# A change to a kernel

A Trainium2 kernel in raw Bass. Each change is traced through the code before it is run; then its result is given, and at the end why.

## The inputs

From the reference program:

~~~python
D_MODEL = 1024
BATCH = 1
SEQ = 512
DEPTH = 1
DEC_BATCH = 8
DEC_SEQ = 16
PAST_LEN = 1024
CHUNK = 64
CONV_W = 4
LRU_WIDTH = 1024
LRU_HEADS = 8
LRU_BLOCK = LRU_WIDTH // LRU_HEADS
LRU_C = 8.0
D_INNER = 2 * D_MODEL
SSD_HEAD_DIM = 64
SSD_HEADS = D_INNER // SSD_HEAD_DIM
SSD_GROUPS = 4
HEADS_PER_GROUP = SSD_HEADS // SSD_GROUPS
D_STATE = 128
SSD_CONV_DIM = D_INNER + 2 * SSD_GROUPS * D_STATE
N_BRANCH = 2
FFN_DIM = 2816
EPS = 1e-6
IN_COLS = 2 * LRU_WIDTH + D_INNER + SSD_CONV_DIM + SSD_HEADS + N_BRANCH * D_MODEL
kernel_name = 'hybrid_rglru_ssd_macaron_stream_step'
~~~

## The kernel

This version passes the check below. Parts that the changes do not touch are left out, as marked.

~~~python
from contextlib import ExitStack
import concourse.bass as bass
from concourse import mybir
F32 = mybir.dt.float32
F32R = mybir.dt.float32r
ACT = mybir.ActivationFunctionType
ALU = mybir.AluOpType
P = 128
D_MODEL = 1024
SEQ, DEC_B, DEC_L = 512, 8, 16
TOK = SEQ + DEC_B * DEC_L
HALF = TOK // 2
KT = D_MODEL // P
NT = TOK // P
FFN = 2816
FFN_GROUPS = [8, 8, 6]
HEADS, HD, NS = 32, 64, 128
GROUPS, HPG = 4, 8
# ... lines 19 to 22 left out
HIST = 3
BLOCKS, BLOCK = TOK // DEC_L, HIST + DEC_L
LAST = SEQ // DEC_L - 1
TAIL = HIST * (1 + DEC_B)
# ... lines 27 to 33 stand in the diff
U_DT, O_DT = U_FFN1 + FFN_UNITS, O_FFN1 + FFN_UNITS
U_GL, O_GL = U_DT + 1, O_DT + 1
U_LRU, O_LRU = U_GL + 1, O_GL + 1
# ... lines 37 to 51 left out
GATE_AFTER = 2
# ... lines 53 to 59 left out
        before, beside, behind, beside_last, middle, late = FILL[g]
# ... lines 61 to 75 left out
U_AT, O_AT = {("gl", 0): U_GL}, {("gl", 0): O_GL}
U_OUT, O_OUT = U_GRP, O_GRP
for name, units, outs in mixer_order():
    U_AT[name], O_AT[name] = U_OUT, O_OUT
    U_OUT, O_OUT = U_OUT + units, O_OUT + outs
U_FFN2, O_FFN2 = U_OUT + KT, O_OUT + KT
U_END, O_FIN = U_FFN2 + FFN_UNITS, O_FFN2 + FFN_UNITS
TAIL_OUTS = 2
STACK = 4
TAIL_DMAS = 4 * STACK + 2
NORM_AT = 2
GBUF_AT = {name: n for n, name in enumerate(
# ... lines 88 to 90 left out
V_LCW, V_BR, V_BI, V_LAM, V_NF1, V_NMIX, V_NF2, V_SNG, V_BG = (128 + x for x in (0, 32, 40, 48, 56, 64, 72, 80, 96))
V_NFIN = 128 + 112
V_SET1, V_END = 120, 248
SQG = PAIRS + 1
SQ_X, SQ_MIX, SQ_GRP, SQ_FFN2, SQ_FIN = 0, NT, NT + KT, NT + KT + GROUPS * SQG, NT + 2 * KT + GROUPS * SQG
# ... lines 96 to 110 left out
N_PARAMS, N_CONST = 25, 17
SEMAPHORES = """const x_half xin0 xin1 xin2 xin3 xin4 params w_in0 w_in1 w_hi_done w_lo_done out_ready out_free
sq_clear sq_done sq_part sq_added sq_summed ln_ready rs_act rs_step xn_done xh_done xl_done raw_v ff_th ff_s ff_hi ff_lo start_v start_a g1_in w_part0 w_part1 w_part2 w_part_hi w_part_lo g1_mm g1_cp hist_mm vec_mm
# ... lines 114 to 119 stand in the diff
def stacked(rows, c):
    return rows.rearrange("r (j c n) -> c r j n", c=STACK, n=P)[c]
def halves(ap):
    return ap.rearrange("p (h c) -> p h c", h=2)
def sampled(ap):
    return ap.rearrange("p (b c) -> p b c", b=DEC_B)
def layer(nc, x_prompt, x_sample, state_lru_conv, state_lru_h, state_ssd_conv, state_ssd_h,
# ... lines 127 to 133 left out
    with ctx:
        def sb(stack, name, shape, dt=F32):
            return stack.enter_context(nc.sbuf_tensor(name, shape, dt))
# ... lines 137 to 142 left out
        resid = sb(ctx, "resid", [P, KT, TOK])
        with ExitStack() as lru:
            yl_hi = sb(lru, "yl_hi", [P, KT, TOK], F32R)
        with ExitStack() as over:
            acc_ssd = sb(over, "acc_ssd", [P, KT, TOK])
# ... lines 148 to 153 stand in the diff
        w_hi = sb(ctx, "w_hi", [P, 2, KT, P], F32R)
        w_lo = sb(ctx, "w_lo", [P, 2, KT, P], F32R)
        ident = sb(ctx, "ident", [P, P])
        ones = sb(ctx, "ones", [P, P])
        le_mask = sb(ctx, "le_mask", [P, 2, P])
# ... lines 159 to 168 left out
        h_tail = sb(ctx, "h_tail", [P, 1 + DEC_B, KT])
        head_row = sb(ctx, "head_row", [P, 3, HEADS])
        eps_col = sb(ctx, "eps_col", [P, 1])
# ... lines 172 to 177 stand in the diff
        g1 = sb(ctx, "g1", [P, KT])
        with ExitStack() as sc:
            x_rows = sb(sc, "x_rows", [P, NT, D_MODEL])
        act_hi = sb(ctx, "act_hi", [P, KT, TOK], F32R)
        act_lo = sb(ctx, "act_lo", [P, KT, TOK], F32R)
        with ExitStack() as sc:
# ... lines 184 to 188 left out
            ff_t = sb(sc, "ff_t", [P, TOK])
            ff_a = sb(sc, "ff_a", [P, TOK])
            ff_g = sb(sc, "ff_g", [P, TOK])
            ff_h = sb(sc, "ff_h", [P, TOK])
            with ExitStack() as first:
                hist_rows = sb(first, "hist_rows", [STACK * DEC_B * HIST, CONV_TILES // STACK, P])
# ... lines 195 to 200 stand in the diff
        mix = ExitStack()
        ext = sb(mix, "ext", [P, BLOCKS, BLOCK])
# ... lines 203 to 220 left out
        with ExitStack() as sc:
# ... lines 222 to 234 left out
            after = sb(sc, "after", [P, HPG, P])
# ... lines 236 to 241 left out
        pu = [ctx.enter_context(nc.psum_tensor(f"pu{i}", [P, 2, 512], F32)) for i in range(2)]
        pn = [ctx.enter_context(nc.psum_tensor(f"pn{i}", [P, 2, 512], F32)) for i in range(2)]
# ... lines 244 to 252 left out
        def v(col, n=1):
            return vec[:, bass.ds(col, n)]
# ... lines 255 to 261 left out
        h_src = state_ssd_h[0].rearrange("b (q two) p n -> q (two p) b n", two=2)
        h_dst = ssd_h_s[0].rearrange("b (q two) p n -> q (two p) b n", two=2)
# ... lines 264 to 271 stand in the diff
            def load(k, base, per, i, src, nk=KT, wide=False):
                side = (base + k) % 2
                if not (isinstance(i, int) and base + per * i + k < 2):
                    sp.wait_ge(s["w_lo_done"], per * i + (base + k - 1))
                dst = w_raw[:, side, 0:nk, :]
                if wide:
                    dst = w_raw[:, side, :, :].rearrange("p (k two) c -> p k (two c)", two=2)
                sp.dma_start(dst, src).then_inc(s[f"w_in{side}"], 16)
            def cols(w, c, k0=0, nk=KT, width=P):
# ... lines 281 to 290 stand in the diff
                    tile0 += n
            for t in range(NT):
                src = x_prompt[0, t * P:(t + 1) * P, :] if t < NT - 1 else x_sample.rearrange("b l d -> (b l) d")
                sp.dma_start(x_rows[:, t, :], src).then_inc(s[f"xin{t}"], 16)
            for c in range(4):
                sp.dma_start(w_raw[:, 0, 2 * c:2 * c + 2, :], cols(ffn1_w_up[0], 0, 2 * c, 2)).then_inc(
# ... lines 297 to 350 left out
        def _(pool):
# ... lines 352 to 491 left out
            def load_merge(m):
                last = GBUF_AT["gl", KT - 1] if m == KT - 2 else max(n for name, n in GBUF_AT.items() if name[1] == m)
# ... lines 494 to 506 left out
            for c in range(STACK):
                last, rest = slice(c * TAIL, c * TAIL + HIST), slice(c * TAIL + HIST, (c + 1) * TAIL)
# ... lines 509 to 517 left out
        def _(pe):
# ... lines 519 to 534 left out
            def unit(ub, ob, per_u, per_o, i, hi, lo, nk=KT, ready=None, amid=None):
                pe.wait_ge(s["w_lo_done"], i * per_u + (ub + 1))
                open_out(i * per_o + ob)
                products(out(ob), ub % 2, [(t, t) for t in range(nk)], hi, lo, ready, amid)
# ... lines 539 to 541 left out
                    ins = pe.matmul(pn[0][:, h, 0:HALF], ones[:, :], rvar[:, h * HALF:(h + 1) * HALF],
                                    start=True, stop=True)
                ins.then_inc(s["sq_summed"], 1)
# ... lines 545 to 560 stand in the diff
                    with pe.Fori(0, KT // 2 - (1 if last else 0)) as i:
                        for k in range(2):
                            unit(ud + k, od + k, 2, 2, i, mid_hi, mid_lo, n, ready=hidden if k == 0 else None)
# ... lines 564 to 569 stand in the diff
                    ins = pe.matmul(fin_sums[:, t:t + 1], rvar[:, t * P:(t + 1) * P], ones[:, 0:1], start=True, stop=True)
                ins.then_inc(s["fin_sum"], 1)
            def last_unit(u, o, hi, lo, nk):
                pe.wait_ge(s["w_lo_done"], u + 1)
# ... lines 574 to 585 left out
            def first_unit():
                open_out(O_FFN1)
                dst = out(O_FFN1)
# ... lines 589 to 598 left out
            def first_rows():
                pe.wait_ge(s["params"], 16 * N_PARAMS)
                pe.wait_ge(s["g1_cp"], 1)
                n = STACK * DEC_B * HIST
                for j in range(CONV_TILES // STACK):
                    ins = pe.transpose(pn[1][:, j // 4, (j % 4) * n:(j % 4 + 1) * n],
                                       hist_rows[:, j, :], ident[0:n, 0:n])
                ins.then_inc(s["hist_mm"], 1)
                pe.wait_ge(s["rs_act"], 1)
                pe.wait_ge(s["rs_step"], 1)
                pe.transpose(pn[0][:, 0, 0:P], vec_rows[:, 0, :], ident[:, :]).then_inc(s["gates_mm"], 1)
                pe.transpose(pn[0][:, 0, P:P + V_SET1], vec_rows[0:V_SET1, 1, :], ident[0:V_SET1, 0:V_SET1])
                n = DEC_B * KT
                pe.transpose(pn[0][:, 1, 0:n], h0_rows[:, :], ident[0:n, 0:n]).then_inc(s["vec_mm"], 1)
# ... lines 613 to 848 left out
        def _(act):
            def cut_weights(u, per, i):
                side = u % 2
                act.wait_ge(s[f"w_in{side}"], i * (8 * per) + 16 * (u // 2 + 1))
                act.activation(w_hi[:, side, :, :], w_raw[:, side, :, :], ACT.Copy).then_inc(s["w_hi_done"], 1)
# ... lines 854 to 856 left out
            def square_tile(sq, side, src, dst=None):
                if not (isinstance(sq, int) and sq < 2):
                    act.wait_ge(s["sq_added"], sq - 1)
                act.activation(dst or squares[:, side, 0:src.shape[1]], src, ACT.Square).then_inc(s["sq_done"], 1)
            def norm_rstd(n, scale, tmp=rtmp[:, :], between=None):
# ... lines 862 to 869 left out
                act.activation(rstd[:, :], tmp, ACT.Exp, scale=-0.5).then_inc(s["rs_act"], 1)
            def norm_cut(k):
                act.wait_ge(s["xn_done"], XN_MIX + k + 1)
# ... lines 873 to 879 stand in the diff
                        act.activation(ff_t[:, :], ff_g[:, :], ACT.Tanh, scale=0.5).then_inc(s["ff_th"], 1)
# ... lines 881 to 907 stand in the diff
                        act.wait_ge(s["out_free"], od + k + 1)
                        square_tile(SQ_FIN + k, 0, resid[:, k, :])
                        act.activation(x_gain[:, k, :], resid[:, k, :], ACT.Copy, scale=v(V_NFIN + k)).then_inc(s["fin_g"], 1)
                        act.wait_ge(s["sq_added"], SQ_FIN + KT - 2)
                        for h in range(2):
                            part = slice(h * HALF, (h + 1) * HALF)
# ... lines 914 to 916 left out
                                token_root(0)
                                act.wait_ge(s["out_free"], O_FIN)
# ... lines 919 to 924 stand in the diff
                act.activation(fin[:, 2, cols], fin[:, 1, cols], ACT.Sqrt).then_inc(s["fin_a"], 1)
            act.dma_start(g1_rows[:, :], norm_ffn1_g[0].rearrange("(k p) -> k p", p=P)).then_inc(s["g1_in"], 16)
            def cut_part(c):
                act.wait_ge(s[f"w_part{c}" if c < 3 else "w_in0"], 16)
                act.activation(w_hi[:, 0, 2 * c:2 * c + 2, :], w_raw[:, 0, 2 * c:2 * c + 2, :], ACT.Copy).then_inc(
# ... lines 930 to 948 left out
            def lru_decay():
                lam = vec[:, V_LAM:V_LAM + KT]
                act.wait_ge(s["start_v"], 1)
                act.activation(lam_t[:, 0, :], lam, ACT.Abs).then_inc(s["start_a"], 1)
                act.wait_ge(s["start_a"], 1)
                act.activation(lam_t[:, 1, :], lam_t[:, 0, :], ACT.Exp, scale=-1.0).then_inc(s["start_a"], 1)
                act.wait_ge(s["start_v"], 2)
                act.activation(lam_t[:, 3, :], lam_t[:, 2, :], ACT.Ln).then_inc(s["start_a"], 1)
# ... lines 957 to 966 left out
            def to_ext(o, n, dst, w, bias):
                pair = pu[o % 2][:, :, 0:HALF].rearrange("p h (b c) -> p h b c", c=DEC_L)
# ... lines 969 to 1239 left out
            with act.Fori(0, KT // 2) as i:
                for k in range(2):
# ... lines 1242 to 1244 left out
                    act.activation(feature_tile(x_hi, i * 2 + k), feature_tile(resid, i * 2 + k), ACT.Copy,
                                   scale=v(i * 2 + (V_NF2 + k))).then_inc(s["xh_done"], 1)
            ffn(U_FFN2, O_FFN2, 22, 2 + GROUPS, act_hi, True)
            def rows_out(t, banks):
                act.wait_ge(s["out_ready"], O_FIN + t + 1)
                act.wait_ge(s["fin_v"], 5 if t < 2 else 10)
                act.activation(y_out[:, t, 0:banks * 512].rearrange("p (b c) -> p b c", b=banks), fin_at[t][:, 0:banks, :], ACT.Copy,
                               scale=fin[:, 5, t:t + 1]).then_inc(s["y_a"], 1)
# ... lines 1253 to 1258 left out
        def _(dve):
            def stt(dst, a, scalar, b, op0, op1):
                return dve.scalar_tensor_tensor(out=dst, in0=a, scalar=scalar, in1=b, op0=op0, op1=op1)
            def cut_weights(u, per, i):
                side = u % 2
                dve.wait_ge(s["w_hi_done"], i * per + (u + 1))
                dve.tensor_tensor(w_lo[:, side, :, :], w_raw[:, side, :, :], w_hi[:, side, :, :].bitcast(F32),
                                  ALU.subtract).then_inc(s["w_lo_done"], 1)
# ... lines 1267 to 1277 left out
            def norm_scale(n, scale, t=rtmp[:, :], between=None, amid=None):
                var, r = rvar[:, :], rstd[:, :]
                def step(j, ins):
# ... lines 1281 to 1292 left out
            def norm_tile(k):
# ... lines 1294 to 1296 left out
                stt(squares[:, k % 2, :], resid[:, k, :], v(V_NMIX + k), rstd[:, :], ALU.mult, ALU.mult).then_inc(s["xn_done"], 1)
            def norm_rest(k):
                dve.wait_ge(s["xh_done"], XH_MIX + (k + 1))
                dve.tensor_tensor(act_lo[:, k, :], squares[:, k % 2, :], act_hi[:, k, :].bitcast(F32),
                                  ALU.subtract).then_inc(s["xl_done"], 1)
            def scale_raw(o):
                dve.wait_ge(s["out_ready"], o + 1)
                dve.tensor_tensor(out(o), out(o), halves(rstd[:, :]), ALU.mult).then_inc(s["raw_v"], 1)
# ... lines 1305 to 1312 stand in the diff
                            cut_weights(uu + 2, 2, i)
                        dve.wait_ge(s["ff_th"], i + (cc + 1))
# ... lines 1315 to 1333 stand in the diff
                        r = halves(feature_tile(resid, i * 2 + k))
                        stt(r, out(od + k), 0.25, r, ALU.mult, ALU.add).then_inc(s["out_free"], 1)
                        if gi == len(FFN_GROUPS) - 1:
                            add_square(i * 2 + ((SQ_FIN if final else SQ_MIX) + k), k)
                            if not final:
# ... lines 1339 to 1349 stand in the diff
                            part = slice(h * HALF, (h + 1) * HALF)
                            r = resid[:, KT - 1, part]
                            if h == 0:
                                dve.wait_ge(s["fin_half"], 1)
                                stt(r, out(O_FIN - 1)[:, h, :], 0.25, r, ALU.mult, ALU.add).then_inc(s["fin_r"], 1)
                            else:
                                token_scale(0)
                                dve.wait_ge(s["out_ready"], O_FIN)
                                stt(r, out(O_FIN - 1)[:, h, :], 0.25, r, ALU.mult, ALU.add).then_inc(s["out_free"], 1)
# ... lines 1359 to 1364 stand in the diff
                chained("fin_v", 5 * part, dve.tensor_scalar(fin[:, 1, cols], fin_sums[:, cols], 1.0 / D_MODEL, EPS, ALU.mult, ALU.add), 1)
            def token_scale(part):
                f = [fin[:, k, (slice(0, 2), slice(2, NT))[part]] for k in range(6)]
                dve.wait_ge(s["fin_a"], part + 1)
# ... lines 1369 to 1372 left out
            def chained(name, base, ins, j):
                ins.then_inc(s[name], 1)
                dve.wait_ge(s[name], base + j)
            def lru_decay():
# ... lines 1377 to 1386 left out
                chained("start_v", 0, dve.tensor_tensor(lt[7], lt[7], lt[6], ALU.add), 8)
                chained("start_v", 0, dve.tensor_scalar(lru_c[:, :], lt[7], -4.0, None, ALU.mult), 9)
# ... lines 1389 to 1397 stand in the diff
                for two in range(2):
                    half = slice(two * HD, (two + 1) * HD)
                    dve.tensor_copy(d_skip[half, :], d_row[half, two::2])
                dve.wait_ge(s["vec_mm"], 1)
                dve.tensor_copy(h0_lru[:, :, :].rearrange("p k b -> p b k"), pn[0][:, 1, 0:KT * DEC_B].rearrange("p (b k) -> p b k", b=DEC_B))
                chained("start_v", 0, dve.tensor_copy(vec[:, :], pn[0][:, 0, 0:V_END]), 1)
# ... lines 1404 to 1416 left out
            for k in range(KT):
                if k % 2 == 0:
                    c = k // 2
                    dve.wait_ge(s["w_part_hi"] if c < 3 else s["w_hi_done"], c + 1 if c < 3 else 1)
                    part = slice(2 * c, 2 * c + 2)
# ... lines 1422 to 1431 left out
            dve.tensor_tensor(halves(dt_raw[:, :]), out(O_DT)[0:HEADS], halves(rstd[0:HEADS, :]), ALU.mult).then_inc(s["out_free"], 1)
# ... lines 1433 to 1438 left out
            dve.tensor_scalar(gl_buf[0], gl_buf[0], 1.0, None, ALU.add).then_inc(s["out_free"], 1)
# ... lines 1440 to 1554 left out
                    dve.tensor_scalar(gl_buf[m], gl_buf[m], 1.0, None, ALU.add).then_inc(s["out_free"], 1)
# ... lines 1556 to 1604 left out
                    dve.tensor_tensor(halves(acc), halves(rstd[:, :]), out(o), ALU.mult).then_inc(s["out_free"], 1)
# ... lines 1606 to 1610 left out
                    dve.tensor_tensor(halves(br_t), halves(rstd[:, :]), out(o), ALU.mult).then_inc(s["out_free"], 1)
# ... lines 1612 to 1615 left out
                    dve.tensor_tensor(halves(acc), halves(acc), out(o), ALU.add).then_inc(s["out_free"], 1)
# ... lines 1617 to 1830 left out
                        halves(feature_tile(x_res, i * 2 + k)), ALU.mult, ALU.add).then_inc(s["out_free"], 1)
# ... lines 1832 to 1868 left out
~~~

## The check

Each version is built for the chip and then run in the instruction-level simulator with its race detector on. The run must end, and the outputs must be finite and agree with the reference within bounds. A version can fail by a data race, a semaphore race, a deadlock, NaN or inf, wrong values, a read of memory that it has not written, or a refusal by the build. The simulator fills memory that was never written with NaN and refuses most reads of bytes that still belong to an earlier tile.

## Change 1, to the kernel above

~~~diff
--- before.py
+++ after.py
@@ -27,7 +27,18 @@
 EPS = 1e-6
 TINY = 1e-30
 GELU_C, GELU_A = 0.7978845608028654, 0.044715
-UP_UNITS = [2 * n for n in FFN_GROUPS]
+PLAIN = [8, 0, 0]
+UP_UNITS = [2 * n for n in PLAIN]
+RUNS = tuple((f, gi) for f in range(2) for gi in range(len(FFN_GROUPS)) if not PLAIN[gi])
+RUN_AT = {run: sum(FFN_GROUPS[gi] for _, gi in RUNS[:n]) for n, run in enumerate(RUNS)}
+KH = KT // 2
+Q_PER, C_PER, SUM_PER, CUT_PER, U_PER = 7, 4, 3, 5, 2
+Q1, Q5, Q6, Q2, Q7, Q3, Q4 = range(1, 8)
+C_G1, C_S3, C_S2, C_UP1 = range(1, 5)
+SUM_A, SUM_S2, SUM_S4 = range(1, 4)
+CUT_S2, CUT_W1, CUT_S31, CUT_S4, CUT_W22 = range(1, 6)
+U_UP2, U_GATE2 = 1, 2
+TN_AT = 2
 FFN_UNITS = sum(UP_UNITS) + 8 * len(FFN_GROUPS)
 PRE_OUTS = NT
 U_FFN1, O_FFN1 = 0, PRE_OUTS
@@ -114,6 +125,7 @@
 hist_in ext_in conv tail_in wg_in gates_mm lru_v lru_a htail_in spill e_out es_in0 es_in1 yl_hi_done yl_lo_done
 dt_v dt_a dt_p after_v da_in0 da_in1 xb_th xb_out z_th ssd_p ssd_a ssd_v bseq
 h0_in0 h0_in1 hs_step old_mm old_cp c_split fs_mm fs_cp ns_mm ns_v hs_out0 hs_out1 hp_mm hp_cp hp_out yz yn_hi_done yn_lo_done br_s gl_th gl_mul gl_out0 gl_out1 gl_in gl_next gl_last gs_add gs_out
+tn_x tn_t tn_v tn_hi tn_lo bn_v bn_hi bn_lo st_in0 st_in1 st_sum st_hi st_lo st_q st_c st_u
 ma_in0 ma_in1 ma_in2 ma_in3 mg_b mg_v mh_done ml_done reload tail_mm tail_cp tails_out fin_half fin_r fin_sq fin_add fin_g fin_sum fin_a fin_v y_a y_v y_dma""".split()
 def feature_tile(buf, i):
     return buf[:, bass.ds(i, 1), :].rearrange("p o n -> p (o n)")
@@ -148,6 +160,8 @@
             es = sb(over, "es", [P, 2, PAIRS, P])
             h0_a = sb(over, "h0_a", [P, 2, DEC_B, NS])
             h0_b = sb(over, "h0_b", [P, 2, DEC_B, NS])
+        with ExitStack() as over:
+            xq = sb(over, "xq", [P, 2, KT, TOK])
         x_hi = sb(ctx, "x_hi", [P, KT, TOK], F32R)
         x_lo = sb(ctx, "x_lo", [P, KT, TOK], F32R)
         w_raw = sb(ctx, "w_raw", [P, 2, KT, P])
@@ -172,6 +186,8 @@
         ln_col = sb(ctx, "ln_col", [P, 1])
         squares = sb(ctx, "squares", [P, 2, TOK])
         rstd = sb(ctx, "rstd", [P, TOK])
+        with ExitStack() as over:
+            s_raw = sb(over, "s_raw", [P, 2, TOK])
         rtmp = sb(ctx, "rtmp", [P, TOK])
         rvar = sb(ctx, "rvar", [P, TOK])
         xss = sb(ctx, "xss", [P, NT])
@@ -195,6 +211,13 @@
                 h0_rows = sb(first, "h0_rows", [DEC_B * KT, P])
                 vec_rows = sb(first, "vec_rows", [P, 2, P])
                 g1_rows = sb(first, "g1_rows", [KT, P])
+            with ExitStack() as seven:
+                s_hi = sb(seven, "s_hi", [P, 3, KH, P], F32R)
+                t_hi = sb(seven, "t_hi", [P, 4, KH, HALF], F32R)
+                with ExitStack() as over:
+                    t_raw = sb(over, "t_raw", [P, 4, KH, HALF])
+                t_lo = sb(seven, "t_lo", [P, 4, KH, HALF], F32R)
+                s_lo = sb(seven, "s_lo", [P, 3, KH, P], F32R)
             y_out = sb(sc, "y_out", [P, NT, D_MODEL])
             fin = sb(sc, "fin", [P, 8, NT])
             x_gain = sb(sc, "x_gain", [P, KT, TOK])
@@ -264,8 +287,22 @@
         hp_dst = ssd_h_p[0, 0].rearrange("(q two) p n -> (two p) q n", two=2)
         def ffn_plan(u, o, ci):
             for gi, n in enumerate(FFN_GROUPS):
-                yield gi, n, u, o, ci, u + 2 * n, o + 2 * n
-                u, o, ci = u + 2 * n + KT, o + 2 * n + KT, ci + n
+                ups = UP_UNITS[gi]
+                yield gi, n, u, o, ci, u + ups, o + ups
+                u, o, ci = u + ups + KT, o + ups + KT, ci + n
+        def run_of(u, gi):
+            return RUN_AT.get((int(u != U_FFN1), gi))
+        def raw_blocks(m):
+            w1, w2 = ((w_raw[:, a, :, :].rearrange("p (s k) c -> p s k c", s=2) for a in range(2)) if m % 2 == 0 else
+                      (xq[:, a, 0:KH, HALF:HALF + 2 * P].rearrange("p k (s c) -> p s k c", s=2) for a in range(2)))
+            both = w_raw[:, :, 0:KH, :] if m % 2 == 0 else xq[:, :, 0:KH, HALF:HALF + P]
+            return w1, w2, both
+        def banks(m):
+            return (pu[0], pu[1]) if m % 2 == 0 else (pn[0], pn[1])
+        def sums(i):
+            return s_raw[:, i, 0:KH * P].rearrange("p (k c) -> p k c", k=KH)
+        def more_sums(i):
+            return squares[:, i, 0:KH * P].rearrange("p (k c) -> p k c", k=KH)
         block = ctx.enter_context(nc.Block())
         @block.sync
         def _(sp):
@@ -281,10 +318,27 @@
                 return w[k0 * P:(k0 + nk) * P, bass.ds(c, width)].rearrange("(k p) c -> p k c", p=P)
             def load_ffn(u, o, ci, w_up, w_down, first):
                 tile0 = 0
-                for gi, n, uu, _, _, ud, _ in ffn_plan(u, o, ci):
-                    with sp.Fori(1 if first and gi == 0 else 0, n) as i:
-                        for k in range(2):
-                            load(k, uu, 2, i, cols(w_up, i * P + (tile0 * P + k * FFN)))
+                for gi, n, uu, oo, _, ud, _ in ffn_plan(u, o, ci):
+                    run = run_of(u, gi)
+                    if run is None:
+                        with sp.Fori(1 if first and gi == 0 else 0, n) as i:
+                            for k in range(2):
+                                load(k, uu, 2, i, cols(w_up, i * P + (tile0 * P + k * FFN)))
+                        read = oo + 2 * n
+                    else:
+                        for i in range(n):
+                            m = run + i
+                            if i == 0:
+                                sp.wait_ge(s["w_lo_done"], uu)
+                            elif i == 1 and gi == 1:
+                                sp.wait_ge(s["out_ready"], read)
+                            else:
+                                sp.wait_ge(s["st_lo"], CUT_PER * (m - 2) + CUT_W22)
+                            w1, w2, _ = raw_blocks(m)
+                            gate, up = (tile0 + i) * P, FFN + (tile0 + i) * P
+                            for dst, c, k0 in ((w2[:, 1], up, 0), (w1[:, 0], gate, 0), (w2[:, 0], up, KH), (w1[:, 1], gate, KH)):
+                                sp.dma_start(dst, cols(w_up, c, k0, KH)).then_inc(s[f"st_in{m % 2}"], 16)
+                        sp.wait_ge(s["st_lo"], CUT_PER * (run + n - 2) + CUT_W22)
                     with sp.Fori(0, KT // 2) as i:
                         for k in range(2):
                             load(k, ud, 2, i, cols(w_down, i * (2 * P) + k * P, tile0, n), n)
@@ -545,16 +599,22 @@
             def ffn(u, o, ci, x_hi, x_lo, mid_hi, mid_lo, xh0, between, after):
                 cut = ("xh_done", "xl_done", xh0, 0)
                 for gi, n, uu, ou, cc, ud, od in ffn_plan(u, o, ci):
+                    run = run_of(u, gi)
+                    if run is not None:
+                        if gi == 1:
+                            fill_flags(int(u != U_FFN1))
+                        for i in range(n):
+                            pair(run + i, cc + i, i, ou)
+                        pe.wait_ge(s["ff_s"], 2 * (cc + n - 1))
                     if gi == 0:
                         if u == U_FFN1:
                             first_unit()
                         else:
                             unit(uu, ou, 2, 2, 0, x_hi, x_lo, ready=cut, amid={5: between})
                         unit(uu + 1, ou + 1, 2, 2, 0, x_hi, x_lo)
-                    with pe.Fori(1 if gi == 0 else 0, n) as i:
-                        for k in range(2):
-                            unit(uu + k, ou + k, 2, 2, i, x_hi, x_lo)
-                    if gi == 0:
+                        with pe.Fori(1, n) as i:
+                            for k in range(2):
+                                unit(uu + k, ou + k, 2, 2, i, x_hi, x_lo)
                         after()
                     hidden = ("ff_hi", "ff_lo", cc, n - 2)
                     last = u == U_FFN2 and gi == len(FFN_GROUPS) - 1
@@ -564,6 +624,55 @@
                     if last:
                         unit(ud + KT - 2, od + KT - 2, 0, 0, 0, mid_hi, mid_lo, n)
                         last_unit(ud + KT - 1, od + KT - 1, mid_hi, mid_lo, n)
+            def fill_flags(f):
+                pe.wait_ge(s["tn_lo"], KH * (f + 1))
+                pe.wait_ge(s["bn_lo"], KH * (f + 1))
+                if f == 0:
+                    pe.wait_ge(s["start_v"], 1)
+                else:
+                    pe.wait_ge(s["tail_cp"], TAIL_OUTS)
+                    pe.wait_ge(s["rs_step"], 4 * (GROUPS + 2) + 4)
+                for bank in (pn[1][:, 0, 0:HALF], pn[0][:, 0, 0:HALF]):
+                    pe.matmul(bank, w_hi[:, 1, 0, :], x_hi[:, KH, 0:HALF], start=True, stop=True)
+            def seventh(dst, hi, lo, b_hi, b_lo, start, stop):
+                for k in range(KH):
+                    for w, a in ((hi, b_hi), (lo, b_hi), (hi, b_lo)):
+                        ins = pe.matmul(dst, w(k), a(k), start=start and k == 0 and w is hi and a is b_hi,
+                                        stop=stop and k == KH - 1 and a is b_lo, skip_group_check=True)
+                ins.then_inc(s["st_q"], 1)
+            def pair(m, tile, i, ob):
+                two, one = banks(m)
+                up1, x, g1_, g2 = two[:, 0, 0:HALF], two[:, 1, 0:HALF], one[:, 0, 0:HALF], one[:, 1, 0:HALF]
+                def wt(buf, side, k0):
+                    return lambda k: buf[:, side, k0 + k, :]
+                def xt(buf, k0, h):
+                    return lambda k: buf[:, k0 + k, h * HALF:(h + 1) * HALF]
+                def tt(buf, j):
+                    return lambda k: buf[:, j, k, :]
+                def q(dst, w, a, start=False, stop=False):
+                    seventh(dst, wt(w_hi if w[0] == "w" else s_hi, *w[1:]), wt(w_lo if w[0] == "w" else s_lo, *w[1:]),
+                            xt(x_hi, *a[1:]) if a[0] == "x" else tt(t_hi, a[1]),
+                            xt(x_lo, *a[1:]) if a[0] == "x" else tt(t_lo, a[1]), start, stop)
+                pe.wait_ge(s["st_lo"], CUT_PER * m + CUT_W1)
+                if i == 0:
+                    pe.wait_ge(s["out_free"], ob - 1)
+                elif i > 1:
+                    pe.wait_ge(s["ff_s"], 2 * (tile - 1))
+                q(x, ("w", 0, 0), ("x", 0, 0), start=True, stop=True)
+                pe.wait_ge(s["st_lo"], CUT_PER * m + CUT_S31)
+                if i == 0:
+                    pe.wait_ge(s["out_free"], ob)
+                q(g2, ("s", 1, 0), ("t", 0), start=True, stop=True)
+                pe.wait_ge(s["st_c"], C_PER * m + C_G1)
+                q(x, ("s", 2, 0), ("t", 1), stop=True)
+                q(g1_, ("w", 0, KH), ("x", KH, 0), stop=True)
+                pe.wait_ge(s["st_c"], C_PER * m + C_S2)
+                q(x, ("s", 0, 0), ("t", 2), stop=True)
+                pe.wait_ge(s["st_lo"], CUT_PER * m + CUT_S4)
+                q(g2, ("w", 1, KH), ("x", KH, 1), stop=True)
+                pe.wait_ge(s["st_lo"], CUT_PER * m + CUT_W22)
+                pe.wait_ge(s["st_c"], C_PER * m + C_UP1)
+                q(up1, ("w", 1, 0), ("t", 3), stop=True)
             def token_sums(part):
                 pe.wait_ge(s["fin_add"], part + 1)
                 for t in ((0, 1), (2, 3, 4))[part]:
@@ -873,7 +982,9 @@
                 act.activation(act_hi[:, k, :], squares[:, k % 2, :], ACT.Copy).then_inc(s["xh_done"], 1)
             def ffn(u, o, ci, n_norm, mid_hi, final):
                 norm_rstd(n_norm, 1.0 / D_MODEL)
+                f = int(final)
                 for gi, n, uu, ou, cc, ud, od in ffn_plan(u, o, ci):
+                    run = run_of(u, gi)
                     def up_pair(i):
                         take(uu, ou, 2, 2, i)
                         act.wait_ge(s["out_free"], i * 2 + (ou + 1))
@@ -881,27 +992,61 @@
                         take(uu + 1, ou + 1, 2, 2, i)
                         act.wait_ge(s["out_free"], i * 2 + (ou + 2))
                         act.activation(feature_tile(mid_hi, i), ff_h[:, :], ACT.Copy).then_inc(s["ff_hi"], 1)
-                    if gi == 0:
-                        up_pair(0)
-                    with act.Fori(1 if gi == 0 else 0, n) as i:
-                        up_pair(i)
-                    if gi == 0 and not final:
-                        lru_decay()
+                    if run is None:
+                        for i in range(n):
+                            up_pair(i)
+                            if TN_AT <= i < TN_AT + KH:
+                                k = i - TN_AT
+                                act.wait_ge(s["tn_v"], KH * f + k + 1)
+                                act.activation(t_hi[:, :, k, :], t_raw[:, :, k, :], ACT.Copy).then_inc(s["tn_hi"], 1)
+                    else:
+                        for i in range(n):
+                            seven_pair(run + i, cc + i, i, mid_hi, i == n - 1, ud)
+                        act.wait_ge(s["ff_s"], 2 * (cc + n))
+                        act.activation(mid_hi[:, n - 1, :], ff_h[:, :], ACT.Copy).then_inc(s["ff_hi"], 1)
                     last = final and gi == len(FFN_GROUPS) - 1
                     if last:
                         act.wait_ge(s["tails_out"], 16 * TAIL_DMAS)
-                    with act.Fori(0, KT // 2 - (1 if last else 0)) as i:
-                        for k in range(2):
+                    def down(i, k, ahead=True):
+                        if ahead:
                             take(ud + k, od + k, 2, 2, i)
-                            if gi == len(FFN_GROUPS) - 1:
-                                act.wait_ge(s["out_free"], i * 2 + (od + k + 1))
-                                square_tile(i * 2 + ((SQ_FIN if final else SQ_MIX) + k), k, feature_tile(resid, i * 2 + k))
-                                if final:
-                                    act.activation(feature_tile(x_gain, i * 2 + k), feature_tile(resid, i * 2 + k), ACT.Copy,
-                                                   scale=v(i * 2 + (V_NFIN + k))).then_inc(s["fin_g"], 1)
-                                else:
-                                    act.activation(feature_tile(x_hi, i * 2 + k), feature_tile(resid, i * 2 + k), ACT.Copy,
-                                                   scale=v(i * 2 + (V_NMIX + k))).then_inc(s["xh_done"], 1)
+                        else:
+                            act.wait_ge(s["out_ready"], i * 2 + (od + k + 1))
+                        if gi == len(FFN_GROUPS) - 1:
+                            act.wait_ge(s["out_free"], i * 2 + (od + k + 1))
+                            square_tile(i * 2 + ((SQ_FIN if final else SQ_MIX) + k), k, feature_tile(resid, i * 2 + k))
+                            if final:
+                                act.activation(feature_tile(x_gain, i * 2 + k), feature_tile(resid, i * 2 + k), ACT.Copy,
+                                               scale=v(i * 2 + (V_NFIN + k))).then_inc(s["fin_g"], 1)
+                            else:
+                                act.activation(feature_tile(x_hi, i * 2 + k), feature_tile(resid, i * 2 + k), ACT.Copy,
+                                               scale=v(i * 2 + (V_NMIX + k))).then_inc(s["xh_done"], 1)
+                    def half_tiles(k):
+                        act.wait_ge(s["bn_v"], 2 * (KH * f + k) + 1)
+                        act.activation(x_hi[:, k, 0:HALF], squares[:, 0, 0:HALF], ACT.Copy).then_inc(s["bn_hi"], 1)
+                        act.wait_ge(s["bn_v"], 2 * (KH * f + k) + 2)
+                        act.activation(x_hi[:, KH + k, :], squares[:, 1, :], ACT.Copy).then_inc(s["bn_hi"], 1)
+                    if gi == 0:
+                        for j in range(KH):
+                            half_tiles(j)
+                            down(j // 2, j % 2)
+                            if j == 1 and not final:
+                                lru_decay()
+                    if gi < len(FFN_GROUPS) - 1:
+                        with act.Fori(KH // 2 if gi == 0 else 0, KT // 2 - 1) as i:
+                            for k in range(2):
+                                down(i, k)
+                        m = run_of(u, gi + 1)
+                        cut_s2(m)
+                        down(KT // 2 - 1, 0, False)
+                        cut_w1(m)
+                        cut_s31(m)
+                        down(KT // 2 - 1, 1, False)
+                        cut_s4(m)
+                    else:
+                        with act.Fori(0, KT // 2 - (1 if last else 0)) as i:
+                            for k in range(2):
+                                down(i, k)
                     if last:
                         act.activation(ln_col[:, :], eps_col[:, :], ACT.Sqrt).then_inc(s["ln_ready"], 1)
                         k = KT - 2
@@ -919,6 +1064,56 @@
                             act.activation(squares[:, 1, part], resid[:, KT - 1, part], ACT.Square).then_inc(s["fin_sq"], 1)
                             act.activation(x_gain[:, KT - 1, part], resid[:, KT - 1, part], ACT.Copy,
                                            scale=v(V_NFIN + KT - 1)).then_inc(s["fin_g"], 1)
+            def cut_s2(m):
+                act.wait_ge(s["st_sum"], SUM_PER * m + SUM_S2)
+                act.activation(s_hi[:, 2, :, :], more_sums(0), ACT.Copy).then_inc(s["st_hi"], 1)
+            def cut_w1(m):
+                act.wait_ge(s[f"st_in{m % 2}"], 64 * (m // 2 + 1))
+                act.activation(w_hi[:, 0, :, :].rearrange("p (s k) c -> p s k c", s=2), raw_blocks(m)[0], ACT.Copy).then_inc(s["st_hi"], 1)
+            def cut_s31(m):
+                act.wait_ge(s["st_sum"], SUM_PER * m + SUM_A)
+                act.activation(s_hi[:, 0:2, :, :].rearrange("p s k c -> p s (k c)"), s_raw[:, :, 0:KH * P], ACT.Copy).then_inc(s["st_hi"], 1)
+            def cut_s4(m):
+                act.wait_ge(s["st_sum"], SUM_PER * m + SUM_S4)
+                act.activation(w_hi[:, 1, KH:KT, :], more_sums(1), ACT.Copy).then_inc(s["st_hi"], 1)
+            def cut_w22(m):
+                act.activation(w_hi[:, 1, 0:KH, :], raw_blocks(m)[1][:, 0], ACT.Copy).then_inc(s["st_hi"], 1)
+            def seven_pair(m, tile, i, mid_hi, end, ud):
+                two, one = banks(m)
+                up1, x, g1_, g2 = two[:, 0, 0:HALF], two[:, 1, 0:HALF], one[:, 0, 0:HALF], one[:, 1, 0:HALF]
+                def q(step):
+                    act.wait_ge(s["st_q"], Q_PER * m + step)
+                q(Q1)
+                act.activation(g1_, x, ACT.Copy).then_inc(s["st_c"], 1)
+                if i:
+                    act.wait_ge(s["ff_s"], 2 * tile)
+                    act.activation(mid_hi[:, i - 1, :], ff_h[:, :], ACT.Copy).then_inc(s["ff_hi"], 1)
+                cut_w22(m)
+                q(Q5)
+                if m:
+                    act.wait_ge(s["st_u"], U_PER * m)
+                act.activation(ff_g[:, HALF:TOK], g2, ACT.Copy).then_inc(s["st_c"], 1)
+                q(Q6)
+                act.activation(ff_g[:, 0:HALF], x, ACT.Copy).then_inc(s["st_c"], 1)
+                if end:
+                    q(Q2)
+                    cut_weights(ud, 0, 0)
+                else:
+                    cut_s2(m + 1)
+                    q(Q2)
+                    cut_w1(m + 1)
+                q(Q7)
+                act.activation(up1, x, ACT.Copy).then_inc(s["st_c"], 1)
+                if not end:
+                    cut_s31(m + 1)
+                    q(Q3)
+                    cut_s4(m + 1)
+                act.wait_ge(s["st_u"], U_PER * m + U_GATE2)
+                act.wait_ge(s["ff_s"], 2 * tile)
+                act.activation(halves(ff_t[:, :]), one[:, :, 0:HALF], ACT.Tanh, scale=0.5).then_inc(s["ff_th"], 1)
+                if end:
+                    q(Q4)
+                    cut_weights(ud + 1, 0, 0)
             def token_root(part):
                 cols = (slice(0, 2), slice(2, NT))[part]
                 act.wait_ge(s["fin_v"], 5 * part + 1)
@@ -1305,8 +1500,10 @@
             def ffn(u, o, ci, n_norm, mid_hi, mid_lo, final):
                 norm_scale(n_norm, 1.0 / D_MODEL)
                 dve.wait_ge(s["rs_step"], n_norm * 4 + 4)
+                f = int(final)
                 for gi, n, uu, ou, cc, ud, od in ffn_plan(u, o, ci):
-                    def up_pair(i, first=False):
+                    run = run_of(u, gi)
+                    def up_pair(i, first=False, amid=None):
                         take(uu, ou, 2, 2, i, not first)
                         dve.tensor_tensor(halves(ff_g[:, :]), halves(rstd[:, :]), out(ou), ALU.mult).then_inc(s["out_free"], 1)
                         if first:
@@ -1315,19 +1512,51 @@
                         stt(ff_a[:, :], ff_t[:, :], 1.0, ff_g[:, :], ALU.add, ALU.mult).then_inc(s["ff_s"], 1)
                         dve.wait_ge(s["ff_s"], i * 2 + (2 * cc + 1))
                         dve.tensor_tensor(ff_a[:, :], ff_a[:, :], rstd[:, :], ALU.mult).then_inc(s["ff_s"], 1)
+                        if amid:
+                            amid()
                         take(uu + 1, ou + 1, 2, 2, i)
                         dve.wait_ge(s["ff_s"], i * 2 + (2 * cc + 2))
                         dve.tensor_tensor(halves(ff_h[:, :]), halves(ff_a[:, :]), out(ou + 1), ALU.mult).then_inc(s["out_free"], 1)
                         dve.wait_ge(s["ff_hi"], i + (cc + 1))
                         dve.tensor_tensor(feature_tile(mid_lo, i), ff_h[:, :], feature_tile(mid_hi, i).bitcast(F32),
                                           ALU.subtract).then_inc(s["ff_lo"], 1)
-                    if gi == 0:
-                        up_pair(0, True)
-                    with dve.Fori(1 if gi == 0 else 0, n) as i:
-                        up_pair(i)
-                    if gi == 0 and not final:
-                        first_rows()
-                        lru_decay()
+                    def gain(k):
+                        return v(V_NF2 + k) if final else g1[:, k:k + 1]
+                    def normed(k):
+                        for j in range(2):
+                            ins = stt(squares[:, j, :], resid[:, k + KH * j, :], gain(k + KH * j), rstd[:, :], ALU.mult, ALU.mult)
+                        chained("tn_x", KH * f, ins, k + 1)
+                    def token_sums_raw(k):
+                        if k:
+                            dve.wait_ge(s["tn_v"], KH * f + k)
+                        normed(k)
+                        t1, t2, t3, t4 = (t_raw[:, j, k, :] for j in range(4))
+                        b11, b12 = squares[:, 0, 0:HALF], squares[:, 0, HALF:TOK]
+                        b21, b22 = squares[:, 1, 0:HALF], squares[:, 1, HALF:TOK]
+                        dve.tensor_tensor(t1, b11, b12, ALU.subtract)
+                        base = 2 * (KH * f + k)
+                        chained("tn_t", base, dve.tensor_tensor(t3, b22, b12, ALU.subtract), 1)
+                        chained("tn_t", base, stt(t2, t3, -1.0, b11, ALU.mult, ALU.subtract), 2)
+                        stt(t4, t2, -1.0, b21, ALU.mult, ALU.subtract).then_inc(s["tn_v"], 1)
+                    def token_sums_lo(k):
+                        dve.wait_ge(s["tn_hi"], KH * f + k + 1)
+                        dve.tensor_tensor(t_lo[:, :, k, :], t_raw[:, :, k, :], t_hi[:, :, k, :].bitcast(F32),
+                                          ALU.subtract).then_inc(s["tn_lo"], 1)
+                    if run is None:
+                        for i in range(n):
+                            lo_of = i - TN_AT - 1
+                            up_pair(i, i == 0, (lambda: token_sums_lo(lo_of)) if 0 <= lo_of < KH else None)
+                            if TN_AT <= i < TN_AT + KH:
+                                if i == TN_AT and final:
+                                    dve.wait_ge(s["tails_out"], 16 * TAIL_DMAS)
+                                    dve.wait_ge(s["hp_out"], 16 * GROUPS)
+                                token_sums_raw(i - TN_AT)
+                    else:
+                        for i in range(n):
+                            seven_pair(run + i, cc + i, i, mid_hi, mid_lo, i == n - 1, ud)
+                        seven_out(run + n - 1, cc + n - 1)
+                        cut_weights(ud + 1, 0, 0)
+                        seven_lo(cc + n - 1, mid_hi, mid_lo, n - 1)
                     last = final and gi == len(FFN_GROUPS) - 1
                     def down(i, k, ahead=True):
                         take(ud + k, od + k, 2, 2, i, ahead)
@@ -1339,11 +1568,51 @@
                                 dve.wait_ge(s["xh_done"], i * 2 + (XH_RAW + k + 1))
                                 stt(feature_tile(x_lo, i * 2 + k), feature_tile(resid, i * 2 + k), v(i * 2 + (V_NMIX + k)),
                                     feature_tile(x_hi, i * 2 + k).bitcast(F32), ALU.mult, ALU.subtract).then_inc(s["xl_done"], 1)
-                    if gi == len(FFN_GROUPS) - 1:
+                    def half_tiles(k):
+                        if k == 0:
+                            dve.wait_ge(s["out_ready"], od)
+                            dve.wait_ge(s["tn_v"], KH * f + KH)
+                        else:
+                            dve.wait_ge(s["bn_lo"], KH * f + k)
+                        part = slice(0, HALF)
+                        stt(squares[:, 0, part], resid[:, k, part], gain(k), rstd[:, part], ALU.mult, ALU.mult).then_inc(s["bn_v"], 1)
+                        stt(squares[:, 1, :], resid[:, k + KH, :], gain(k + KH), rstd[:, :], ALU.mult, ALU.mult).then_inc(s["bn_v"], 1)
+                    def half_tiles_lo(k):
+                        part = slice(0, HALF)
+                        dve.wait_ge(s["bn_hi"], 2 * (KH * f + k) + 1)
+                        dve.tensor_tensor(x_lo[:, k, part], squares[:, 0, part], x_hi[:, k, part].bitcast(F32), ALU.subtract)
+                        dve.wait_ge(s["bn_hi"], 2 * (KH * f + k) + 2)
+                        dve.tensor_tensor(x_lo[:, k + KH, :], squares[:, 1, :], x_hi[:, k + KH, :].bitcast(F32),
+                                          ALU.subtract).then_inc(s["bn_lo"], 1)
+                    if gi == 0:
+                        for j in range(KH):
+                            half_tiles(j)
+                            half_tiles_lo(j)
+                            down(j // 2, j % 2)
+                            if j == 1 and not final:
+                                first_rows()
+                                lru_decay()
+                    if gi < len(FFN_GROUPS) - 1:
+                        with dve.Fori(KH // 2 if gi == 0 else 0, KT // 2 - 1) as i:
+                            for k in range(2):
+                                down(i, k)
+                        m = run_of(u, gi + 1)
+                        add_blocks(m)
+                        cut_s2(m)
+                        down(KT // 2 - 1, 0, False)
+                        cut_w1(m)
+                        cut_s31(m)
+                        down(KT // 2 - 1, 1, False)
+                    else:
                         clear_sum(GROUPS + 2 if final else 0)
-                    with dve.Fori(0, KT // 2 - (1 if last else 0)) as i:
-                        for k in range(2):
-                            down(i, k)
+                        if not final:
+                            dve.wait_ge(s["const"], N_CONST)
+                            dve.wait_ge(s["st_q"], Q_PER * (run + n))
+                            dve.tensor_tensor(after[:, :, :], le_mask[:, 0:1, :].to_broadcast([P, HPG, P]),
+                                              ident[:, :].unsqueeze(1).to_broadcast([P, HPG, P]), ALU.subtract).then_inc(s["after_v"], 1)
+                        with dve.Fori(0, KT // 2 - (1 if last else 0)) as i:
+                            for k in range(2):
+                                down(i, k)
                     if last:
                         down(KT // 2 - 1, 0, False)
                         for h in range(2):
@@ -1359,6 +1628,71 @@
                             dve.wait_ge(s["fin_sq"], h + 1)
                             dve.tensor_tensor(rvar[:, part], rvar[:, part], squares[:, 1, part], ALU.add).then_inc(s["fin_add"], 1)
                             token_var(h)
+            def add_blocks(m):
+                w1, w2, both = raw_blocks(m)
+                base = SUM_PER * m
+                dve.wait_ge(s[f"st_in{m % 2}"], 64 * (m // 2 + 1))
+                if m in RUN_AT.values():
+                    dve.wait_ge(s["bn_lo"], KH * (1 + (m >= RUN_AT[1, 1])))
+                if m:
+                    dve.wait_ge(s["st_lo"], CUT_PER * (m - 1) + CUT_S4)
+                pair_sums = s_raw[:, :, 0:KH * P].rearrange("p s (k c) -> p s k c", k=KH)
+                chained("st_sum", base, dve.tensor_tensor(pair_sums, both, w2[:, 1:2].to_broadcast([P, 2, KH, P]), ALU.add), SUM_A)
+                chained("st_sum", base, dve.tensor_tensor(more_sums(0), sums(1), w1[:, 0], ALU.add), SUM_S2)
+                dve.tensor_tensor(more_sums(1), more_sums(0), w1[:, 1], ALU.add).then_inc(s["st_sum"], 1)
+            def cut_done(m, step):
+                dve.wait_ge(s["st_hi"], CUT_PER * m + step)
+            def cut_s2(m):
+                cut_done(m, CUT_S2)
+                dve.tensor_tensor(s_lo[:, 2, :, :], more_sums(0), s_hi[:, 2, :, :].bitcast(F32), ALU.subtract).then_inc(s["st_lo"], 1)
+            def cut_w1(m):
+                cut_done(m, CUT_W1)
+                dve.tensor_tensor(w_lo[:, 0, :, :].rearrange("p (s k) c -> p s k c", s=2), raw_blocks(m)[0],
+                                  w_hi[:, 0, :, :].bitcast(F32).rearrange("p (s k) c -> p s k c", s=2), ALU.subtract).then_inc(s["st_lo"], 1)
+            def cut_s31(m):
+                cut_done(m, CUT_S31)
+                dve.tensor_tensor(s_lo[:, 0:2, :, :].rearrange("p s k c -> p s (k c)"), s_raw[:, :, 0:KH * P],
+                                  s_hi[:, 0:2, :, :].bitcast(F32).rearrange("p s k c -> p s (k c)"), ALU.subtract).then_inc(s["st_lo"], 1)
+            def cut_s4(m):
+                cut_done(m, CUT_S4)
+                dve.tensor_tensor(w_lo[:, 1, KH:KT, :], more_sums(1), w_hi[:, 1, KH:KT, :].bitcast(F32), ALU.subtract).then_inc(s["st_lo"], 1)
+            def cut_w22(m):
+                cut_done(m, CUT_W22)
+                dve.tensor_tensor(w_lo[:, 1, 0:KH, :], raw_blocks(m)[1][:, 0], w_hi[:, 1, 0:KH, :].bitcast(F32), ALU.subtract).then_inc(s["st_lo"], 1)
+            def seven_gate(m, tile):
+                dve.wait_ge(s["ff_th"], tile + 1)
+                dve.wait_ge(s["ff_s"], 2 * tile)
+                stt(halves(ff_a[:, :]), halves(ff_t[:, :]), 1.0, banks(m)[1][:, :, 0:HALF], ALU.add, ALU.mult).then_inc(s["ff_s"], 1)
+            def seven_out(m, tile):
+                seven_gate(m, tile)
+                dve.wait_ge(s["st_q"], Q_PER * m + Q4)
+                dve.wait_ge(s["ff_s"], 2 * tile + 1)
+                dve.wait_ge(s["ff_lo"], tile)
+                stt(halves(ff_h[:, :]), halves(ff_a[:, :]), -1.0, banks(m)[0][:, :, 0:HALF], ALU.mult, ALU.mult).then_inc(s["ff_s"], 1)
+            def seven_lo(tile, mid_hi, mid_lo, j):
+                dve.wait_ge(s["ff_hi"], tile + 1)
+                dve.tensor_tensor(mid_lo[:, j, :], ff_h[:, :], mid_hi[:, j, :].bitcast(F32), ALU.subtract).then_inc(s["ff_lo"], 1)
+            def seven_pair(m, tile, i, mid_hi, mid_lo, end, ud):
+                two, one = banks(m)
+                if i:
+                    seven_out(m - 1, tile - 1)
+                cut_s4(m)
+                if i:
+                    seven_lo(tile - 1, mid_hi, mid_lo, i - 1)
+                cut_w22(m)
+                if end:
+                    cut_weights(ud, 0, 0)
+                else:
+                    add_blocks(m + 1)
+                    cut_s2(m + 1)
+                    cut_w1(m + 1)
+                dve.wait_ge(s["st_c"], C_PER * m + C_UP1)
+                x, g2 = two[:, 1, 0:HALF], one[:, 1, 0:HALF]
+                dve.tensor_tensor(x, x, ff_g[:, HALF:TOK], ALU.add).then_inc(s["st_u"], 1)
+                dve.wait_ge(s["st_q"], Q_PER * m + Q3)
+                dve.tensor_tensor(g2, g2, ff_g[:, 0:HALF], ALU.add).then_inc(s["st_u"], 1)
+                if not end:
+                    cut_s31(m + 1)
             def token_var(part):
                 cols = (slice(0, 2), slice(2, NT))[part]
                 dve.wait_ge(s["fin_sum"], part + 1)
@@ -1389,9 +1723,6 @@
                 for n, (a, b) in enumerate(((V_SCW, V_SCB + 24), (V_BR, V_BI + KT), (V_SNG, V_BG + 2 * KT))):
                     chained("start_v", 0, dve.tensor_scalar(vec[:, a:b], vec[:, a:b], 0.5, None, ALU.mult), 10 + n)
             def first_rows():
-                dve.wait_ge(s["const"], N_CONST)
-                dve.tensor_tensor(after[:, :, :], le_mask[:, 0:1, :].to_broadcast([P, HPG, P]),
-                                  ident[:, :].unsqueeze(1).to_broadcast([P, HPG, P]), ALU.subtract).then_inc(s["after_v"], 1)
                 dve.wait_ge(s["hist_mm"], 1)
                 dve.tensor_copy(tail[:, :, HIST:TAIL].rearrange("p (b c) w -> p b c w", b=2),
                                 pn[1][:, :, 0:384].rearrange("p b (c w) -> p b c w", c=16))
~~~

### Trace

1. The diff, in order.
 - Constants: `PLAIN = [8, 0, 0]`, so `UP_UNITS` becomes [16, 0, 0]. Groups 1 and 2 of each FFN become "runs" of seven products. New tags count `st_q`, `st_c`, `st_sum`, `st_hi`/`st_lo` and `st_u`.
 - Semaphores: `tn_*`, `bn_*` and `st_*` are added.
 - Overlays: `xq` over the bytes of `x_hi`/`x_lo`, `s_raw` over `rtmp`/`rvar`, and `s_hi`, `t_hi`, `t_raw`/`t_lo`, `s_lo` over `hist_rows` to `g1_rows` and beyond.
 - Helpers: `ffn_plan`, `run_of`, `raw_blocks`, `banks`.
 - SP: four DMAs per pair into `w_raw` or `xq`.
 - PE: `fill_flags`, `seventh`, `pair`.
 - ACT: hi cuts, copies between PSUM banks, tanh.
 - DVE: token sums, half tiles, block sums, lo cuts, final combinations. The `after` mask moves to the last group.

2. Algebra. Let a11 and a12 be the gate halves, and a21 and a22 the up halves.
 - `pair_sums` gives a11+a21 and a22+a21. `more_sums(0)` adds a11, and `more_sums(1)` adds a12.
 - t1=b11-b12, t3=b22-b12, t2=-(t3+b11), t4=-t2-b21.
 - This is Winograd's form with the up rows negated. x holds a11·b11, then adds s2·t2, then s3·t3. `up1` adds a22·t4. The -1.0 in `seven_out` restores the sign.
 - `x` and `g2` receive `ff_g`'s halves, P5 and U2, as needed. The values agree.

3. Run numbers. `RUNS` is (0,1), (0,2), (1,1), (1,2), and `RUN_AT` is 0, 8, 14, 22, all even. Each run therefore starts with `two, one = pu[0], pu[1]`, and odd m uses `pn[0], pn[1]`.

4. Do the accumulating products meet set bits? `g1_` and `up1` are seeded by ACT copies and then take matmuls with start=False. By the Trainium skill's PSUM page such a matmul adds only where the bit is set. In `pu`, the earlier units wrote all 320 columns. In `pn`, `fill_flags` writes bank 0 of each with start=True. No later start=True touches those two banks within a run, because `x` and `g2` are the bank 1 halves. This closes.

5. Does `xq` destroy live tokens? Odd m writes columns 320 to 575 of `x_hi` and `x_lo`, tiles 0 to 3. Plain up units read these, and SP waits `out_ready` >= `read` = 5+16 = 21 before m=1. Half tiles use only columns 0 to 319 there. The right half of tiles 4 to 7 lies outside `0:KH`. Closed.

6. Are the first rows overwritten by `s_hi`? The listed rows take 4096+512+1024+512 = 6144 bytes, and `s_hi` takes 3·4·128·4 = 6144, so `t_hi`, written during the plain loop, lies past them. `s_hi` is first written after DVE's `first_rows`, which waits for `hist_mm` and `vec_mm`. Closed.

7. `t_lo` occupies `t_raw`'s bytes. `token_sums_lo(k)` subtracts in place at the same k after `tn_hi`, with equal shapes. Closed.

8. DMA counts: 4·16 = 64 per m, waited as `64 * (m // 2 + 1)`. The next load of that side follows `st_lo` 5(m-2)+5. Closed.

9. Who owns `pu` when a run starts? `pair` at i=0 writes:
 `pe.wait_ge(s["st_lo"], CUT_PER * m + CUT_W1)`
 `pe.wait_ge(s["out_free"], ob - 1)`
 `q(x, ("w", 0, 0), ("x", 0, 0), start=True, stop=True)`, with x = `pu[0][:, 1, 0:HALF]`.
 The full `out_free` >= `ob` comes only before `g2`, in `pu[1]`. Is output ob-1 then in `pu[1]`?

10. Numbers for step 9. `PRE_OUTS = NT`, TOK = 512+128 = 640, NT = 5, so `O_FFN1` = 5. Group 0 has 16 up outputs, 5 to 20, and 8 down outputs, 21 to 28. Group 1 has o = 29, and `pair(..., ou)` gets ob = 29. `to_ext` shows `pu[o % 2]` as the buffer of output o; the definition of `out` itself is left out. Output 28 then lies in `pu[0]` and output 27 in `pu[1]`.

11. What does `out_free` >= 28 mean? ACT waits `out_free` >= `od + k + 1` before it reads the `resid` updated from output od+k, so a count of 28 covers outputs 0 to 27. Output 28 need not be released. The run adds nothing to `out_free`, and its output numbers do not advance, so no offset hides here.

12. Does the other wait order it? DVE's order is `add_blocks(0)`, `cut_s2`, `down(3, 0)`, `cut_w1`, `cut_s31`, `down(3, 1)`. CUT_W1 brings `st_lo` to 2 and comes before `down(3, 1)`, the reader of output 28: `stt(r, out(od + k), 0.25, r, ...)`. `fill_flags` waits for `tn_lo`, `bn_lo` and `start_v`, all of them earlier than `down(3, 1)`. Nothing makes Q1 wait for that read.

13. In time: PE finishes the unit of output 28 and raises `out_ready` to 29. DVE, which may already have finished `cut_w1` during that unit, starts to read both banks of `pu[0]`. PE next runs `fill_flags`' two matmuls in `pn`, then Q1 with start=True into bank 1 of `pu[0]`, which DVE reads. The Trainium skill's PSUM page says that a TensorE write and a VectorE read of one bank and quadrant at once collide. Even apart from timing, the read and the overwrite are unordered.

14. Does group 2 differ? There o = 29+8 = 37, odd again, and output 36 is in `pu[0]`: the same pattern at m=8. FFN2's parity depends on left-out mixer counts, but the first run already decides.

15. Remaining places. `x` and `g2` additions have one PSUM input each, as do `seven_gate` and `seven_out`, which is legal for VectorE. `ff_s` gains 2 per tile as before. The cyclic waits of ACT, DVE and PE in a middle pair (cut S4 after Q3, W22 after Q1) show an order that can proceed. `clear_sum` comes after the run's last use of `s_raw` on DVE.

16. Weighing: the algebra, counts and overlays hold. The hand-over of `pu` assumes an even first output number, while it is 29. Forecast: the race detector reports PE's Q1 write of `pu[0]` bank 1 against DVE's read of output 28. The left-out definition of `out` is the only reservation.

Verdict before the run: it fails with a data race (chance of passing: 12 in 100).

### Result

The version failed with a data race.

~~~text
PsumBankConflict: PSUM bank conflict (core 0): DVE READ(pu0) and the earlier PE WRITE(pu0) both use PSUM bank 1, partitions 0-31, and nothing orders them: the earlier instruction is PE instruction #1220 and engine DVE is only synchronized with PE instructions through #1206.
Prior Instruction I-1578 :  PE Matmult out=[dt.float32@pu0_set+512:[[1024, 128], [1, 320]]] in=[dt.float32r@x_lo_set+1920:[[5120, 128], [1, 320]], dt.float32r@w_hi_set+384:[[2048, 128], [1, 128]]] start_tensor_calc=False stop_tensor_calc=True tile_size=(128, 128) tile_position=(0, 0)  update:S[st_q]++1
Current Instruction I-13587 : DVE TensorScalarPtr wait:S[out_ready]>=29 out=[dt.float32@resid_set+4480:[[5120, 128], [1, 640]]] in=[dt.float32@pu0_set:[[1024, 128], [512, 2], [1, 320]], 0.25, dt.float32@resid_set+4480:[[5120, 128], [1, 640]]] op0=AluOpType.mult reverse0=False op1=AluOpType.add reverse1=False apply_transpose=False is_tensor_scalar_addr=False is_scalar_tensor_tensor=True is_tensor_tensor_scan=False negate_second_output=False  update:S[out_free]++1
~~~

## Trying a fix

Steps 9 to 12 found this fault. The message pairs PE's pu0 write at element 512 with DVE's read of output 28, which waits `out_ready` >= 29. Q1 may pass on `out_free` >= 28, so it needs the count of 29, `ob`.

~~~diff
--- before.py
+++ after.py
@@ -656,11 +656,9 @@
                 pe.wait_ge(s["st_lo"], CUT_PER * m + CUT_W1)
                 if i == 0:
-                    pe.wait_ge(s["out_free"], ob - 1)
+                    pe.wait_ge(s["out_free"], ob)
                 elif i > 1:
                     pe.wait_ge(s["ff_s"], 2 * (tile - 1))
                 q(x, ("w", 0, 0), ("x", 0, 0), start=True, stop=True)
                 pe.wait_ge(s["st_lo"], CUT_PER * m + CUT_S31)
-                if i == 0:
-                    pe.wait_ge(s["out_free"], ob)
                 q(g2, ("s", 1, 0), ("t", 0), start=True, stop=True)
                 pe.wait_ge(s["st_c"], C_PER * m + C_G1)
~~~

With `ob` awaited before Q1, both output tensors are released for either parity of `ob`, in all four runs, and the later wait is redundant. DVE reaches `down(3, 1)` after cuts that need only loads and ACT, so no cycle with Q1 appears. The count 29 is reached by output 28. The remaining risk is a later fault hidden until now, in overlays or the moved `after` mask, whose lines are partly left out. Chance of passing: 77 in 100.

The patched version failed with a data race.

~~~text
RaceCondition: Single-core race (core 0)
WRITE(w_hi) without proper synchronization with prior op READ(w_hi) which is PE instruction #9916, but this WRITE is only synchronized with PE instructions through #9910.
Prior Instruction I-9032 :  PE Matmult out=[dt.float32@pu1_set+512:[[1024, 128], [1, 320]]] in=[dt.float32r@act_lo_set+320:[[5120, 128], [1, 320]], dt.float32r@w_hi_set:[[2048, 128], [1, 128]]] start_tensor_calc=False stop_tensor_calc=False tile_size=(128, 128) tile_position=(0, 0) 
Current Instruction I-12774 : ACT Activation wait:S[st_in0]>=512 out=[dt.float32r@w_hi_set:[[2048, 128], [1, 1024]]] in=[dt.float32@w_raw_set:[[2048, 128], [1, 1024]], 0, 1, 0] func=ActivationFunctionType.Copy  update:S[st_hi]++1
~~~

### A second try, on top of the first

The first fault is gone; another that it hid now shows. ACT waits `st_in0` >= 512 = 64·8, so m is 14, 15 only by `st_in1`: this is `cut_w1(14)` of FFN2, writing side 0. PE's #9916 reads side 0, tile 0, with `act_lo`, which is `mid_hi`'s partner: a down unit. ACT has just waited for the down unit `ud + 6`, likely ending at #9910, and #9916 is the sixth product of `ud + 7`. So `ud + 7` has side 0 and `U_FFN2` is odd. The change fixes W1 at side 0, which suits only FFN1, where `U_FFN1` is 0. The same slip stands where `cut_weights(ud, 0, 0)` follows Q2: with odd `ud` it overwrites operands of Q3 and Q4. W1 must take the side of `ud` and W2 the other, in every cut, product and `fill_flags`.

~~~diff
--- before.py
+++ after.py
@@ -300,4 +300,7 @@
         def banks(m):
             return (pu[0], pu[1]) if m % 2 == 0 else (pn[0], pn[1])
+        def sides(m):
+            side = (U_FFN2 if m >= RUN_AT[1, 1] else U_FFN1) % 2
+            return side, 1 - side
         def sums(i):
             return s_raw[:, i, 0:KH * P].rearrange("p (k c) -> p k c", k=KH)
@@ -634,5 +637,5 @@
                     pe.wait_ge(s["rs_step"], 4 * (GROUPS + 2) + 4)
                 for bank in (pn[1][:, 0, 0:HALF], pn[0][:, 0, 0:HALF]):
-                    pe.matmul(bank, w_hi[:, 1, 0, :], x_hi[:, KH, 0:HALF], start=True, stop=True)
+                    pe.matmul(bank, w_hi[:, sides(RUN_AT[f, 1])[1], 0, :], x_hi[:, KH, 0:HALF], start=True, stop=True)
             def seventh(dst, hi, lo, b_hi, b_lo, start, stop):
                 for k in range(KH):
@@ -651,4 +654,6 @@
                     return lambda k: buf[:, j, k, :]
                 def q(dst, w, a, start=False, stop=False):
+                    if w[0] == "w":
+                        w = ("w", sides(m)[w[1]], w[2])
                     seventh(dst, wt(w_hi if w[0] == "w" else s_hi, *w[1:]), wt(w_lo if w[0] == "w" else s_lo, *w[1:]),
                             xt(x_hi, *a[1:]) if a[0] == "x" else tt(t_hi, a[1]),
@@ -1068,5 +1073,5 @@
             def cut_w1(m):
                 act.wait_ge(s[f"st_in{m % 2}"], 64 * (m // 2 + 1))
-                act.activation(w_hi[:, 0, :, :].rearrange("p (s k) c -> p s k c", s=2), raw_blocks(m)[0], ACT.Copy).then_inc(s["st_hi"], 1)
+                act.activation(w_hi[:, sides(m)[0], :, :].rearrange("p (s k) c -> p s k c", s=2), raw_blocks(m)[0], ACT.Copy).then_inc(s["st_hi"], 1)
             def cut_s31(m):
                 act.wait_ge(s["st_sum"], SUM_PER * m + SUM_A)
@@ -1074,7 +1079,7 @@
             def cut_s4(m):
                 act.wait_ge(s["st_sum"], SUM_PER * m + SUM_S4)
-                act.activation(w_hi[:, 1, KH:KT, :], more_sums(1), ACT.Copy).then_inc(s["st_hi"], 1)
+                act.activation(w_hi[:, sides(m)[1], KH:KT, :], more_sums(1), ACT.Copy).then_inc(s["st_hi"], 1)
             def cut_w22(m):
-                act.activation(w_hi[:, 1, 0:KH, :], raw_blocks(m)[1][:, 0], ACT.Copy).then_inc(s["st_hi"], 1)
+                act.activation(w_hi[:, sides(m)[1], 0:KH, :], raw_blocks(m)[1][:, 0], ACT.Copy).then_inc(s["st_hi"], 1)
             def seven_pair(m, tile, i, mid_hi, end, ud):
                 two, one = banks(m)
@@ -1646,6 +1651,7 @@
             def cut_w1(m):
                 cut_done(m, CUT_W1)
-                dve.tensor_tensor(w_lo[:, 0, :, :].rearrange("p (s k) c -> p s k c", s=2), raw_blocks(m)[0],
-                                  w_hi[:, 0, :, :].bitcast(F32).rearrange("p (s k) c -> p s k c", s=2), ALU.subtract).then_inc(s["st_lo"], 1)
+                side = sides(m)[0]
+                dve.tensor_tensor(w_lo[:, side, :, :].rearrange("p (s k) c -> p s k c", s=2), raw_blocks(m)[0],
+                                  w_hi[:, side, :, :].bitcast(F32).rearrange("p (s k) c -> p s k c", s=2), ALU.subtract).then_inc(s["st_lo"], 1)
             def cut_s31(m):
                 cut_done(m, CUT_S31)
@@ -1654,8 +1660,10 @@
             def cut_s4(m):
                 cut_done(m, CUT_S4)
-                dve.tensor_tensor(w_lo[:, 1, KH:KT, :], more_sums(1), w_hi[:, 1, KH:KT, :].bitcast(F32), ALU.subtract).then_inc(s["st_lo"], 1)
+                side = sides(m)[1]
+                dve.tensor_tensor(w_lo[:, side, KH:KT, :], more_sums(1), w_hi[:, side, KH:KT, :].bitcast(F32), ALU.subtract).then_inc(s["st_lo"], 1)
             def cut_w22(m):
                 cut_done(m, CUT_W22)
-                dve.tensor_tensor(w_lo[:, 1, 0:KH, :], raw_blocks(m)[1][:, 0], w_hi[:, 1, 0:KH, :].bitcast(F32), ALU.subtract).then_inc(s["st_lo"], 1)
+                side = sides(m)[1]
+                dve.tensor_tensor(w_lo[:, side, 0:KH, :], raw_blocks(m)[1][:, 0], w_hi[:, side, 0:KH, :].bitcast(F32), ALU.subtract).then_inc(s["st_lo"], 1)
             def seven_gate(m, tile):
                 dve.wait_ge(s["ff_th"], tile + 1)
~~~

In FFN2 `cut_w1` now writes the side of `ud + 6`, which ACT and DVE have seen finished, and `cut_s4` the side of `ud + 7`. At a run's end `ud` meets the side that Q2 frees and `ud + 1` the side that Q4 frees. `fill_flags` reads the slot of W22, cut only after Q1. The raw loads keep their sides, since whole-run waits guard them. No count changes. A further fault later in FFN2 remains possible. Chance of passing: 74 in 100.

The patched version passed the check.

The pass confirms both repairs under the simulator; the patched version was not run on a chip. With even `U_FFN2`, `sides` would change nothing, so odd is confirmed. "`mid_hi`'s partner" guesses at a left-out call. The patch cures both faults and keeps the change. In FFN2 its full wait asks more of Q1 than x needs, since x lies in `pu[0]` and output `ob - 1` in `pu[1]`. But `g1_` and `g2` lie in `pu[1]` and do need that output released. The removed wait covered `g2` alone: ACT's copy into `g1_` waits only for Q1, so the full wait before Q1 now orders it too. No run tested the `fill_flags` hunk alone.

## Why change 1 failed

Two rules decide, both from the code's counts and the messages. A writer of a PSUM buffer must be ordered after the last read of what the buffer held before, here, where a run takes over `pu`, through the `out_free` count that includes the buffer's last output. A weight side is free only after the last unit of that side's parity. Before the change, runs did not exist: units took sides by `ub % 2` and the cuts by `u % 2`, so parity followed the unit number, and `open_out` likely held each output back until its buffer was released.

A chip could be harmed too. By the Trainium skill's PSUM page, accesses that overlap in time bring status 1004 and wrong reads, and a Q1 before the read overwrites the bank 1 half of output 28 anyway.

The trace in hindsight. Steps 9 to 13 hold and decided the first fault. Step 10's reservation about `out` is settled: output 28 is in `pu0`. Step 14's second place, m=8, is mended by the same line. It left FFN2's parity open, and that is where the second fault lay: the second message and the pass give an odd `U_FFN2` and, with the last down output in `pu1`, an even `O_FFN2`. The trace never asked which weight side the last down unit still read, so step 16 named only one of the two hand-overs that fail. Step 16 is also wrong to imply that an even first output number would make the hand-over of `pu` safe: the last output would then lie in `pu[1]`, and ACT's copy into `g1_` after Q1 would not be ordered after DVE's read of it. For FFN2 the patched version ties both weight sides to `U_FFN2`.

To carry over. When new work takes over alternating buffers at a fixed parity, PSUM outputs and weight sides alike, compute the real number of the last output and unit in each place where it runs, and check that each write, on whichever engine, is ordered after the last use of the buffer that it writes.
